# A change to a kernel

A Trainium2 kernel in Tile for eight cores. Each change is traced through the code before it is run; then its result is given, and at the end why.

## The inputs

From the reference program:

~~~python
D_MODEL = 1024
BATCH = 1
SEQ = 1024
DEPTH = 1
D_MIX = D_MODEL
SB_HEADS = 8
HEAD_DIM = 64
SB_WIDTH = SB_HEADS * HEAD_DIM
CONV_GROUPS = 8
CONV_WIDTH = D_MIX - SB_WIDTH
CONV_K = 3
SB_BLOCK = 128
N_KEYS = 128
N_EXPERTS = N_KEYS * N_KEYS
PEER_HEADS = 8
PEER_DK = 256
D_HALF = PEER_DK // 2
PEER_TOPK = 16
PEER_CHUNK = 128
EPS = 1e-6
kernel_name = "hymba_sb_conv_peer_block"
_drawn_inputs = setup_float32
def setup_float32(seed: int = 0) -> dict:
    key = jax.random.key(0)
    ks = jax.random.split(key, 14)
    f32 = jnp.float32
    nrm = lambda k, shape, s: jax.random.normal(k, shape, f32) * s
    gain = lambda k, shape: 1.0 + 0.02 * jax.random.normal(k, shape, f32)
    return {
        "x": jax.random.normal(ks[0], (BATCH, SEQ, D_MODEL), f32),
        "mix_norm_g": gain(ks[1], (DEPTH, D_MODEL)),
        "w_in": nrm(ks[2], (DEPTH, D_MODEL, 3 * SB_WIDTH + 3 * CONV_WIDTH), D_MODEL ** -0.5),
        "conv_w": nrm(ks[3], (DEPTH, CONV_K, CONV_WIDTH), 0.5),
        "conv_b": nrm(ks[4], (DEPTH, CONV_WIDTH), 0.02),
        "attn_out_g": gain(ks[5], (DEPTH, SB_WIDTH)),
        "conv_out_g": gain(ks[6], (DEPTH, CONV_WIDTH)),
        "w_out": nrm(ks[7], (DEPTH, D_MIX, D_MODEL), D_MIX ** -0.5),
        "ffn_norm_g": gain(ks[8], (DEPTH, D_MODEL)),
        "peer_wq": nrm(ks[9], (DEPTH, D_MODEL, PEER_HEADS * PEER_DK), D_MODEL ** -0.5),
        "peer_keys": nrm(ks[10], (DEPTH, 2, PEER_HEADS, N_KEYS, D_HALF), D_HALF ** -0.5),
        "peer_u": nrm(ks[11], (DEPTH, N_EXPERTS, D_MODEL), D_MODEL ** -0.5),
        "peer_v": nrm(ks[12], (DEPTH, N_EXPERTS, D_MODEL), 0.5),
        "final_norm_g": gain(ks[13], (D_MODEL,)),
    }
def setup_float32(seed=0):
    import zlib
    import numpy as np
    out = dict(_drawn_inputs(seed))
    spreads = {}
    factors = {}
    for name, (base, spread) in spreads.items():
        noise = np.random.default_rng([zlib.crc32(name.encode()), seed]).standard_normal(out[name].shape)
        drawn = base * np.exp(spread * noise) if base else spread * noise
        out[name] = __import__('jax').numpy.asarray(drawn.astype(out[name].dtype))
    for name, factor in factors.items():
        out[name] = (out[name] * factor).astype(out[name].dtype)
    return out
def setup_inputs():
    return {k: jnp.asarray(v).astype(jnp.bfloat16) for k, v in setup_float32(0).items()}
~~~

## The kernel

This version passes the check below. Lines that stand in the diff are not repeated here, as marked.

~~~python
import concourse.bass as bass
from concourse import mybir
ACT = mybir.ActivationFunctionType
OP = mybir.AluOpType
BF = mybir.dt.bfloat16
F32 = mybir.dt.float32
I32 = mybir.dt.int32
AX = mybir.AxisListType
GROUPS = [list(range(8))]
def input_shard_spec():
    return {
        "peer_u": (None, ("core_a", "core_b", "hbm"), None),
        "peer_v": (None, ("core_a", "core_b", "hbm"), None),
    }
def kernel(tc, ins, outs):
    nc = tc.nc
    x_d = ins["x"][0]
    w_in_d = ins["w_in"][0]
    w_out_d = ins["w_out"][0]
    wq_d = ins["peer_wq"][0]
    keys_d = ins["peer_keys"][0]
    u_d = ins["peer_u"][0]
    v_d = ins["peer_v"][0]
    out_d = outs[0][0]
    pid = nc.sync.partition_id()
    def exchange(out_ap, in_ap, **pat):
        with tc.collective(replica_groups=GROUPS, shared_outs=[out_ap], sems=1) as cc:
            (recv,) = cc.sems
            inc = cc.remote_dma_broadcast_einops(out_ap, in_ap, remote_sem=recv, **pat)
            cc.wait_inc(recv, inc, acquire=[out_ap])
    pers_cm = tc.sbuf_pool(name="pers", bufs=1)
    pers = pers_cm.__enter__()
    ps_cm = tc.psum_pool(name="psum", bufs=1)
    ps = ps_cm.__enter__()
    def mm_tile(shape=(128, 512), dt=F32):
        return ps.tile(list(shape), dt, name="mm", tag="mm", bufs=3)
    def ut_tile(shape=(128, 8, 128), dt=BF):
        return ps.tile(list(shape), dt, name="ut", tag="ut", bufs=2)
    def av_tile(shape=(128, 512), dt=F32):
        return ps.tile(list(shape), dt, name="av", tag="av", bufs=1)
    def w_tile(shape=(128, 512), dt=F32):
        return ps.tile(list(shape), dt, name="wps", tag="wps", bufs=2)
    def after(inst, target):
# ... lines 44 to 105 stand in the diff
        nc.vector.tensor_scalar(t[:rows], ms, scale, 1e-6, op0=OP.mult, op1=OP.add)
        nc.gpsimd.tensor_tensor(out=r[:rows], in0=t[:rows], in1=mhalf[:rows].to_broadcast([rows, ms.shape[1]]), op=OP.pow)
        return r
    mid_cm = tc.sbuf_pool(name="mid", bufs=1)
    mid = mid_cm.__enter__()
    wq = mid.tile([128, 8, 2048], BF, name="wq", offset=0)
    wout = mid.tile([128, 8, 1024], BF, name="wout", offset=32768)
    us_cm = tc.sbuf_pool(name="ustp", bufs=1, side="right", reuse_waits="tile")
    us = us_cm.__enter__()
    fc_cm = tc.sbuf_pool(name="frontC", bufs=1)
# ... lines 116 to 146 stand in the diff
        t = us.tile([128, 1024], BF, name="ust", tag="ust", bufs=12)
        nc.sync.dma_start(out=t[:], in_=u_v[j])
        ust.append(t)
    x_own = []
    for h in range(2):
        t = fc.tile([128, 512], BF, name=f"xown{h}")
# ... lines 153 to 163 stand in the diff
        nc.sync.dma_start(out=kraw[:, two::2, :], in_=keys_d[two].rearrange("h n d -> n h d"))
    wq_v = wq_d.rearrange("(c p) n -> p c n", p=128)
    def load_wq(c, target):
# ... lines 167 to 177 stand in the diff
    def keys_group(q):
        tp = ut_tile()
        for k in range(8):
            nc.tensor.transpose(tp[:, k, :], kraw[:, q * 8 + k, :], ident[:])
        nc.vector.tensor_copy(keysT[:, q * 8:(q + 1) * 8, :], tp[:])
    ms_cm = tc.manual_schedule(engines={mybir.EngineType.PE})
    ms_cm.__enter__()
    def warm(n):
# ... lines 186 to 200 stand in the diff
    rb = [fa.tile([128, 512], F32, name=f"rb{th}") for th in range(2)]
    def xtr(n):
        tp = ut_tile()
        for c in range(8):
            nc.tensor.transpose(tp[:, c, :], xt[n][:, c * 128:(c + 1) * 128], ident[:])
        nc.vector.tensor_copy(xT[:, :, n * 128:(n + 1) * 128], tp[:])
        junk = fa.tile([128, 1024], BF, name="junk", tag="junk", bufs=1)
        nc.scalar.activation(junk[:], xt[n][:], ACT.Square, accum_out=ssq[n // 4][:, n % 4:n % 4 + 1])
    def rows(th):
        r = rstd(ssq[th][:], 1.0 / 1024, 128)
        rhl = fa.tile([128, 8], BF, name="rhl", tag="rhl", bufs=2)
        nc.vector.tensor_copy(rhl[:, 0:4], r[:])
        nc.vector.tensor_tensor(out=rhl[:, 4:8], in0=r[:], in1=rhl[:, 0:4], op=OP.subtract)
        rTp = ut_tile([8, 128])
        nc.tensor.transpose(rTp[:], rhl[:], ident[:])
        rTs = fa.tile([8, 128], BF, name="rTs", tag="rTs", bufs=2)
        nc.vector.tensor_copy(rTs[:], rTp[:])
        rbp = w_tile()
        for k in range(4):
            nc.tensor.matmul(rbp[:, k * 128:(k + 1) * 128], lhsT=selr[:, k, :], rhs=rTs[:], start=True, stop=True)
        nc.scalar.copy(rb[th][:], rbp[:])
    def proj(th, g, mid=None):
        sl = slice(th * 512, (th + 1) * 512)
        p = mm_tile()
        for c in range(8):
            nc.tensor.matmul(p[:], lhsT=wS[:, c, g].rearrange("p a b -> p (a b)"), rhs=xT[:, c, sl], start=(c == 0), stop=(c == 7))
        if g == 0:
            nc.vector.scalar_tensor_tensor(qz[0:64, sl], p[0:64], 0.125, rb[th][0:64], op0=OP.mult, op1=OP.mult)
            nc.vector.tensor_tensor(out=pj[0][64:128, sl], in0=p[64:128], in1=rb[th][64:128], op=OP.mult)
        else:
            nc.vector.tensor_tensor(out=pj[g][:, sl], in0=p[:], in1=rb[th][:], op=OP.mult)
    qz = fc.tile([128, 1024], BF, name="qz")
    nc.gpsimd.memset(qz[64:128, :], 0.0)
    vt = fc.tile([128, 8, 2, 64], BF, name="vt")
    def vtr(th):
        vps = ut_tile([128, 4, 64])
        for k in range(4):
# ... lines 238 to 281 stand in the diff
                nc.vector.tensor_tensor(out=s_[:, c0:c0 + 128], in0=s_[:, c0:c0 + 128], in1=cmask[:], op=OP.mult)
            sp[h, j] = (s_, c0, diag)
            if j == nj - 1:
# ... lines 285 to 295 stand in the diff
        lp = mm_tile()
        nc.tensor.matmul(lp[:, c0:512], lhsT=kT[:, j * 128:(j + 1) * 128], rhs=qz[:, 512 * h + c0:512 * h + 512], start=True, stop=False)
        if j < 4 * h + 3:
            c1 = sp[h, j + 1][1]
            nc.tensor.matmul(lp[:, c1:512], lhsT=negones[:], rhs=S[h, j][:, c1:512], start=False, stop=False)
        nc.tensor.matmul(lp[:, c0:512], lhsT=negL[:], rhs=s_[:, c0:512], start=False, stop=True)
        at = fb.tile([128, 512], BF, name="at", tag="at", bufs=3)
        nc.scalar.activation(at[:, c0:512], lp[:, c0:512], ACT.Exp)
        if diag:
            nc.vector.tensor_tensor(out=at[:, c0:c0 + 128], in0=at[:, c0:c0 + 128], in1=cmask[:], op=OP.min)
        ats[h, j] = at
    avp = {}
    def av(h, j):
        s_, c0, diag = sp[h, j]
        if j == 4 * h + 3:
            avp[h] = av_tile()
            nc.tensor.matmul(avp[h][:], lhsT=negones[:], rhs=wsrc[:], start=True, stop=False)
        nc.tensor.matmul(avp[h][:, c0:512], lhsT=vt[:, j].rearrange("p a b -> p (a b)"), rhs=ats[h, j][:, c0:512], start=False, stop=(j == 0))
# ... lines 314 to 326 stand in the diff
        for r in range(8):
            for part in range(2):
                rows_ = slice(64 * part, 64 * part + 64)
                for dh in range(2):
                    nc.tensor.matmul(wps[part][64 * dh:64 * dh + 64, :], lhsT=rv[rows_, r, :], rhs=wout[rows_, r, dh * 512:(dh + 1) * 512], start=(r == 0), stop=(r == 7))
            if r == 1:
                for dh in range(2):
                    for r2_ in range(8):
                        nc.tensor.matmul(sps[64 * dh:64 * dh + 64], lhsT=sq[:, r2_, :], rhs=half2[:], start=(r2_ == 0), stop=(r2_ == 7))
        rr = rstd(sps[:], 1.0 / 512, 128)
        acc = x1[h]
        nc.vector.scalar_tensor_tensor(acc[:], wps[0][:], rr[:, 0:1], x_own[h][:], op0=OP.mult, op1=OP.add)
        nc.vector.scalar_tensor_tensor(acc[:], wps[1][:], rr[:, 1:2], acc[:], op0=OP.mult, op1=OP.add)
    xnf = [fb.tile([128, 512], F32, name="xnf", tag="xnf", bufs=1) for h in range(2)]
    def fnorm(h):
        acc = x1[h]
        junk2 = fb.tile([128, 512], BF, name="junk2", tag="junk2", bufs=1)
        ss2 = fb.tile([128, 1], F32, name="ss2", tag="ss2", bufs=2)
        nc.scalar.activation(junk2[:], acc[:], ACT.Square, accum_out=ss2[:])
        sp2 = ut_tile([128, 1], F32)
        nc.tensor.matmul(sp2[:], lhsT=pair[:], rhs=ss2[:], start=True, stop=True)
        r2 = rstd(sp2[:], 1.0 / 1024, 128)
        nc.vector.tensor_scalar(xnf[h][:], acc[:], r2[:, 0:1], None, op0=OP.mult)
    def xntr(h):
        tp = ut_tile([128, 4, 128], F32)
        for k in range(4):
            nc.tensor.transpose(tp[:, k, :], xnf[h][:, k * 128:(k + 1) * 128], identf[:])
# ... lines 354 to 438 stand in the diff
        for k in range(4):
            hc = g * 4 + k
            for h in range(2):
                for c in range(8):
                    nc.tensor.matmul(p[:, k, h * 64:(h + 1) * 64], lhsT=wq[:, c, hc * 128:(hc + 1) * 128], rhs=xnT[h][:, c, :], start=(c == 0), stop=(c == 7))
        nc.vector.tensor_copy(qTt[:, g * 4:(g + 1) * 4, :], p[:])
    def scores(g):
        p = ut_tile([128, 4, 128], F32)
        for k in range(4):
            hc = g * 4 + k
            nc.tensor.matmul(p[:, k, :], lhsT=qTt[:, hc, :], rhs=keysT[:, hc, :], start=True, stop=True)
        nc.vector.scalar_tensor_tensor(sci[:, g * 4:(g + 1) * 4, :], p[:].bitcast(I32), -128, ii[:].unsqueeze(1).to_broadcast([128, 4, 128]), op0=OP.bitwise_and, op1=OP.bitwise_or)
    qproj(0)
# ... lines 452 to 458 stand in the diff
    late_cm = tc.sbuf_pool(name="late", bufs=1, reuse_waits="tile")
    late = late_cm.__enter__()
    V = late.tile([128, 16, 1024], BF, name="V")
    v_v = v_d.rearrange("(j e) d -> e j d", e=128)
    for j in range(0, 16, 4):
        nc.sync.dma_start(out=V[:, j:j + 4, :], in_=v_v[:, j:j + 4, :])
    wrt = [late.tile([128, 8, 16, 32], BF, name="wr", tag="wr", bufs=2) for _ in range(4)]
    rt_cm = tc.sbuf_pool(name="routing", bufs=1, reuse_waits="tile")
    rtp_ = rt_cm.__enter__()
    ws = [rtp_.tile([128, 128, 32], BF, name="ws", tag="ws", bufs=2) for _ in range(4)]
    vals = rtp_.tile([128, 16, 16], F32, name="vals")
    for hc in range(16):
        nc.vector.max(out=vals[:, hc, 0:8], in_=sc[:, hc, :])
        nc.vector.match_replace(out=sc[:, hc, :], in_to_replace=vals[:, hc, 0:8], in_values=sc[:, hc, :], imm_value=-3.0e38)
        nc.vector.max(out=vals[:, hc, 8:16], in_=sc[:, hc, :])
    vv = vals[:].rearrange("p (h two) k -> p h two k", two=2)
    vi = rtp_.tile([128, 16, 16], I32, name="vi")
    nc.vector.tensor_single_scalar(vi[:], vals[:].bitcast(I32), 127, op=OP.bitwise_and)
    viv = vi[:].rearrange("p (h two) k -> p h two k", two=2)
    i1s = rtp_.tile([128, 8, 16], I32, name="i1s")
    nc.vector.tensor_single_scalar(i1s[:], viv[:, :, 0, :], 7, op=OP.logical_shift_left)
    cand = rtp_.tile([128, 8, 16, 16], F32, name="cand")
    ci2 = sc[:].rearrange("p x n -> p (x n)").bitcast(I32)
    ci4 = ci2.rearrange("p (h a b) -> p h a b", h=8, a=16)
    off = rtp_.tile([128, 16], F32, name="off")
    nc.vector.tensor_copy(off[:], vals[:, :, 3])
    vo = rtp_.tile([128, 16, 16], F32, name="vo")
    nc.vector.tensor_tensor(out=vo[:], in0=vals[:], in1=off[:].unsqueeze(2).to_broadcast([128, 16, 16]), op=OP.subtract)
    vov = vo[:].rearrange("p (h two) k -> p h two k", two=2)
    nc.vector.tensor_single_scalar(vov[:, :, 0, :], vov[:, :, 0, :], 1.0 / 64, op=OP.add)
    B4 = [128, 8, 16, 16]
    nc.vector.tensor_tensor(out=cand[:], in0=vov[:, :, 0, :].unsqueeze(3).to_broadcast(B4), in1=vov[:, :, 1, :].unsqueeze(2).to_broadcast(B4), op=OP.add)
    nc.vector.tensor_tensor(out=ci4, in0=i1s[:].unsqueeze(3).to_broadcast(B4), in1=viv[:, :, 1, :].unsqueeze(2).to_broadcast(B4), op=OP.bitwise_or)
    cf = cand[:].rearrange("p h a b -> p (h a b)").bitcast(I32)
    nc.vector.scalar_tensor_tensor(cf, cf, -16384, ci2, op0=OP.bitwise_and, op1=OP.bitwise_or)
    best = rtp_.tile([128, 8, 16], F32, name="best")
    for hh in range(8):
        cv = cand[:, hh].rearrange("p a b -> p (a b)")
        nc.vector.max(out=best[:, hh, 0:8], in_=cv)
        nc.vector.match_replace(out=cv, in_to_replace=best[:, hh, 0:8], in_values=cv, imm_value=-3.0e38)
        nc.vector.max(out=best[:, hh, 8:16], in_=cv)
    bi = best[:].bitcast(I32)
    r1i = rtp_.tile([128, 128], I32, name="r1i")
    r2i = rtp_.tile([128, 128], I32, name="r2i")
    bif = bi.rearrange("p h k -> p (h k)")
    nc.vector.tensor_scalar(r1i[:], bif, 7, 127, op0=OP.logical_shift_right, op1=OP.bitwise_and)
    nc.vector.tensor_single_scalar(r2i[:], bif, 127, op=OP.bitwise_and)
    rt = rtp_.tile([128, 3, 128], BF, name="rt")
    nc.vector.tensor_copy(rt[:, 0, :], r1i[:])
    nc.vector.tensor_copy(rt[:, 1, :], r2i[:])
    ex = rtp_.tile([128, 8, 16], F32, name="ex")
    nc.vector.tensor_tensor(out=ex[:], in0=best[:], in1=best[:, :, 0:1].to_broadcast([128, 8, 16]), op=OP.subtract)
    th_ = rtp_.tile([128, 8, 16], F32, name="th_")
    nc.scalar.activation(th_[:], ex[:], ACT.Tanh, scale=0.5)
    nc.vector.tensor_scalar(ex[:], th_[:], -1.0, 1.0, op0=OP.mult, op1=OP.add)
    nc.vector.reciprocal(ex[:], ex[:])
    nc.vector.scalar_tensor_tensor(ex[:], th_[:], 1.0, ex[:], op0=OP.add, op1=OP.mult)
    sm = rtp_.tile([128, 8], F32, name="sm")
    nc.vector.tensor_reduce(out=sm[:], in_=ex[:], axis=AX.X, op=OP.add)
    nc.vector.reciprocal(sm[:], sm[:])
    nc.vector.tensor_tensor(out=rt[:, 2, :].rearrange("p (h k) -> p h k", h=8), in0=ex[:], in1=sm[:].unsqueeze(2).to_broadcast([128, 8, 16]), op=OP.mult)
    rtp = ut_tile([128, 3, 128])
    for k in range(3):
        nc.tensor.transpose(rtp[:, k, :], rt[:, k, :], ident[:])
    rT = rtp_.tile([128, 3, 128], BF, name="rT")
    nc.vector.tensor_copy(rT[:], rtp[:])
    wr = []
    for q in range(4):
        for t16 in range(2):
            o2 = rtp_.tile([128, 128, 16], BF, name="o2", tag="o2", bufs=2)
            o1 = rtp_.tile([128, 128, 16], BF, name="o1", tag="o1", bufs=2)
            tsl = slice(q * 32 + t16 * 16, q * 32 + t16 * 16 + 16)
            col = lambda k: rT[:, k, tsl].unsqueeze(1).to_broadcast([128, 128, 16])
            nc.vector.tensor_tensor(out=o2[:], in0=iot[:], in1=col(1), op=OP.is_equal)
            nc.vector.tensor_tensor(out=o1[:], in0=iot[:], in1=col(0), op=OP.is_equal)
            nc.vector.tensor_tensor(out=o1[:], in0=o1[:], in1=col(2), op=OP.mult)
            for t4 in range(4):
                wp = w_tile([128, 4, 128])
                for k in range(4):
                    nc.tensor.matmul(wp[:, k, :], lhsT=o2[:, :, t4 * 4 + k], rhs=o1[:, :, t4 * 4 + k], start=True, stop=True)
                tb = t16 * 16 + t4 * 4
                nc.scalar.copy(ws[q][:, :, tb:tb + 4].rearrange("p i t -> p t i"), wp[:])
        wrq = wrt[q]
        exchange(wrq[:].rearrange("p r j t -> p r (j t)"), ws[q][:].rearrange("p (s j) t -> p s (j t)", s=8), rearrange="R p S x -> S p R x")
        wr.append(wrq)
# ... lines 544 to 550 stand in the diff
    for h in range(2):
        F = av_tile()
        for pp in range(4):
            pc = h * 4 + pp
            q, o = pc // 2, (pc % 2) * 16
            g3 = G[:, :, pc, :].rearrange("p j (r a) -> p j r a", r=8)
            nc.vector.tensor_tensor(out=g3, in0=g3, in1=wr[q][:, :, :, o:o + 16].rearrange("p r j a -> p j r a"), op=OP.mult)
            pb = tail.tile([128, 1024], BF, name="pb", tag="pb", bufs=2)
            for dh in range(2):
                dp = mm_tile()
                for j in range(16):
                    nc.tensor.matmul(dp[:], lhsT=G[:, j, pc, :], rhs=V[:, j, dh * 512:(dh + 1) * 512], start=(j == 0), stop=(j == 15))
                if dh == 0:
                    nc.scalar.copy(pb[:, 0:512], dp[:])
                else:
                    nc.vector.tensor_copy(pb[:, 512:1024], dp[:])
            rp = tail.tile([128, 1024], BF, name="rp", tag="rp", bufs=2)
            exchange(rp[:], pb[:], rearrange="R (S a) d -> S (R a) d")
            for dh in range(2):
                nc.tensor.matmul(F[64 * dh:64 * dh + 64, :], lhsT=sel[:, pp, :], rhs=rp[:, dh * 512:(dh + 1) * 512], start=(pp == 0), stop=(pp == 3))
        nc.vector.tensor_tensor(out=x1[h][:], in0=F[:], in1=x1[h][:], op=OP.add)
        junk3 = tail.tile([128, 512], BF, name="junk3", tag="junk3", bufs=2)
        ss3 = tail.tile([128, 1], F32, name="ss3", tag="ss3", bufs=2)
        nc.scalar.activation(junk3[:], x1[h][:], ACT.Square, accum_out=ss3[:])
        sp3 = ut_tile([128, 1], F32)
        nc.tensor.matmul(sp3[:], lhsT=pair[:], rhs=ss3[:], start=True, stop=True)
        r3 = rstd(sp3[:], 1.0 / 1024, 128)
        ob = tail.tile([128, 512], BF, name="ob", tag="ob", bufs=2)
        nc.vector.scalar_tensor_tensor(ob[:], x1[h][:], r3[:, 0:1], fg[:], op0=OP.mult, op1=OP.mult)
        og = tail.tile([128, 8, 512], BF, name="og", tag="og", bufs=2)
        exchange(og[:], ob[:], repeat="R p d -> S p R d")
        for dh in range(2):
# ... lines 583 to 588 stand in the diff
    pers_cm.__exit__(None, None, None)
~~~

## The check

Each version is built for the chip and then run in the instruction-level simulator with its race detector on. The run must end, and the outputs must be finite and agree with the reference within bounds. A version can fail by a data race, a semaphore race, a deadlock, NaN or inf, wrong values, a read of memory that it has not written, or a refusal by the build. The simulator fills memory that was never written with NaN and refuses most reads of bytes that still belong to an earlier tile. Tile gives a tile its slot at its first write; tiles of one tag take their slots in the order in which the code first writes them, while other ready work may be reordered; a deadlock over slots is found when the kernel is built.

## Change 1, to the kernel above

~~~diff
--- before.py
+++ after.py
@@ -44,62 +44,59 @@
         tc.add_manual_dep(inst.ins, target.ins.name, mybir.DependencyInfo(mybir.DependencyClass.Sync, mybir.DependencyReason.DATA), reason="order")
     ut_cm = tc.sbuf_pool(name="utp", bufs=1, side="right")
     utp = ut_cm.__enter__()
-    tmp_cm = tc.sbuf_pool(name="tmp", bufs=1, side="right")
-    tmp = tmp_cm.__enter__()
-    di = tmp.tile([128, 128], I32, name="di")
+    wsrc = pers.tile([128, 512], BF, name="wsrc")
+    nc.vector.memset(wsrc[:], 0.0)
+    negones = pers.tile([128, 128], BF, name="negones")
+    nc.vector.memset(negones[:], -1.0)
+    df = pers.tile([128, 128], F32, name="df")
+    di = ii = pers.tile([128, 128], I32, name="ii")
     nc.gpsimd.iota(di[:], [[1, 128]], base=0, channel_multiplier=-1)
-    df = tmp.tile([128, 128], F32, name="df")
     nc.vector.tensor_copy(df[:], di[:])
     ident = pers.tile([128, 128], BF, name="ident")
     nc.vector.tensor_single_scalar(ident[:], df[:], 0.0, op=OP.is_equal)
-    cmask = pers.tile([128, 128], BF, name="cmask")
-    nc.vector.tensor_single_scalar(cmask[:], df[:], 0.0, op=OP.is_gt)
-    negL = pers.tile([128, 128], BF, name="negL")
-    nc.vector.tensor_scalar(negL[:], df[:], 0.0, -1.0, op0=OP.is_le, op1=OP.mult)
-    negones = pers.tile([128, 128], BF, name="negones")
-    nc.vector.memset(negones[:], -1.0)
-    ii = pers.tile([128, 128], I32, name="ii")
-    nc.gpsimd.iota(ii[:], [[1, 128]], base=0, channel_multiplier=0)
-    iob = pers.tile([128, 128], BF, name="iob")
-    nc.vector.tensor_copy(iob[:], ii[:])
-    half2 = pers.tile([128, 2], BF, name="half2")
-    nc.vector.memset(half2[:], 0.0)
-    nc.vector.memset(half2[0:64, 0:1], 1.0)
-    nc.vector.memset(half2[64:128, 1:2], 1.0)
-    qscale = pers.tile([128, 1], F32, name="qscale")
-    nc.vector.memset(qscale[0:64, :], 0.125)
-    nc.vector.memset(qscale[64:128, :], 1.0)
     mhalf = pers.tile([128, 1], F32, name="mhalf")
     nc.vector.memset(mhalf[:], -0.5)
+    nc.gpsimd.iota(ii[:], [[1, 128]], base=0, channel_multiplier=0)
+    cmask = pers.tile([128, 128], BF, name="cmask")
+    negL = pers.tile([128, 128], BF, name="negL")
+    half2 = pers.tile([128, 2], BF, name="half2")
     pair = pers.tile([128, 128], F32, name="pair")
-    pr2 = tmp.tile([128, 128], F32, name="pr2")
-    nc.vector.tensor_single_scalar(pair[:], df[:], 0.0, op=OP.is_equal)
-    for off in (64.0, -64.0):
-        nc.vector.tensor_single_scalar(pr2[:], df[:], off, op=OP.is_equal)
-        nc.vector.tensor_tensor(out=pair[:], in0=pair[:], in1=pr2[:], op=OP.add)
     identf = pers.tile([128, 128], F32, name="identf")
-    nc.vector.tensor_single_scalar(identf[:], df[:], 0.0, op=OP.is_equal)
     iot = pers.tile([128, 128, 16], BF, name="iot")
-    nc.vector.tensor_copy(iot[:], iob[:].unsqueeze(2).to_broadcast([128, 128, 16]))
-    pmi = tmp.tile([128, 64], I32, name="pmi")
-    nc.gpsimd.iota(pmi[:], [[0, 64]], base=0, channel_multiplier=1)
-    nc.vector.tensor_single_scalar(pmi[:], pmi[:], 15, op=OP.bitwise_and)
-    pmf = tmp.tile([128, 64], F32, name="pmf")
-    nc.vector.tensor_copy(pmf[:], pmi[:])
-    iof = tmp.tile([128, 64], F32, name="iof")
-    nc.vector.tensor_copy(iof[:], ii[:, 0:64])
-    nc.vector.tensor_tensor(out=pmf[:], in0=iof[:], in1=pmf[:], op=OP.subtract)
     sel = pers.tile([128, 4, 64], BF, name="sel")
-    for pp in range(4):
-        nc.vector.tensor_single_scalar(sel[:, pp, :], pmf[:], 16.0 * pp, op=OP.is_equal)
-    tmp_cm.__exit__(None, None, None)
+    def consts_attention():
+        nc.vector.tensor_single_scalar(cmask[:], df[:], 0.0, op=OP.is_gt)
+        nc.vector.tensor_scalar(negL[:], df[:], 0.0, -1.0, op0=OP.is_le, op1=OP.mult)
+        nc.vector.memset(half2[:], 0.0)
+        nc.vector.memset(half2[0:64, 0:1], 1.0)
+        nc.vector.memset(half2[64:128, 1:2], 1.0)
+    def consts_late(tmp):
+        pr2 = tmp.tile([128, 128], F32, name="pr2")
+        nc.vector.tensor_single_scalar(pair[:], df[:], 0.0, op=OP.is_equal)
+        for off in (64.0, -64.0):
+            nc.vector.tensor_single_scalar(pr2[:], df[:], off, op=OP.is_equal)
+            nc.vector.tensor_tensor(out=pair[:], in0=pair[:], in1=pr2[:], op=OP.add)
+        iob = tmp.tile([128, 128], BF, name="iob")
+        nc.vector.tensor_copy(iob[:], ii[:])
+        nc.vector.tensor_copy(iot[:], iob[:].unsqueeze(2).to_broadcast([128, 128, 16]))
+        pmi = tmp.tile([128, 64], I32, name="pmi")
+        nc.gpsimd.iota(pmi[:], [[0, 64]], base=0, channel_multiplier=1)
+        nc.vector.tensor_single_scalar(pmi[:], pmi[:], 15, op=OP.bitwise_and)
+        pmf = tmp.tile([128, 64], F32, name="pmf")
+        nc.vector.tensor_copy(pmf[:], pmi[:])
+        iof = tmp.tile([128, 64], F32, name="iof")
+        nc.vector.tensor_copy(iof[:], ii[:, 0:64])
+        nc.vector.tensor_tensor(out=pmf[:], in0=iof[:], in1=pmf[:], op=OP.subtract)
+        for pp in range(4):
+            nc.vector.tensor_single_scalar(sel[:, pp, :], pmf[:], 16.0 * pp, op=OP.is_equal)
     UT = utp.tile([128, 16, 8, 128], BF, name="UT")
     xn_all = [utp.tile([128, 8, 8, 64], BF, name=f"xn_all{h}") for h in range(2)]
     xnT = [pers.tile([128, 8, 64], BF, name=f"xnT{h}") for h in range(2)]
     x1 = [pers.tile([128, 512], F32, name=f"x1_{h}") for h in range(2)]
     keysT = pers.tile([128, 16, 128], BF, name="keysT")
     fg = pers.tile([128, 512], BF, name="fg")
-    gT = pers.tile([128, 28], F32, name="gT")
+    gT = pers.tile([128, 24], F32, name="gT")
+    cT = pers.tile([128, 4], F32, name="cT")
     def rstd(ms, scale, rows):
         t = pers.tile([128, ms.shape[1]], F32, name="rs_t", tag="rs_t", bufs=4)
         r = pers.tile([128, ms.shape[1]], F32, name="rs_r", tag="rs_r", bufs=4)
@@ -116,31 +113,35 @@
     fc = fc_cm.__enter__()
     fa_cm = tc.sbuf_pool(name="frontA", bufs=1)
     fa = fa_cm.__enter__()
-    selr = fa.tile([8, 4, 128], BF, name="selr")
-    seltmp = fa.tile([8, 4], F32, name="seltmp")
-    nc.vector.tensor_tensor(out=seltmp[:], in0=identf[0:8, 0:4], in1=identf[0:8, 4:8], op=OP.add)
-    nc.vector.tensor_copy(selr[:], seltmp[:].unsqueeze(2).to_broadcast([8, 4, 128]))
+    graw = fc.tile([24, 128], BF, name="graw")
+    nc.scalar.dma_start(out=graw[0:8, :], in_=ins["mix_norm_g"][0].rearrange("(r f) -> r f", r=8))
+    nc.scalar.dma_start(out=graw[8:16, :], in_=ins["ffn_norm_g"][0].rearrange("(r f) -> r f", r=8))
+    nc.scalar.dma_start(out=graw[16:24, 0:64], in_=ins["attn_out_g"][0].rearrange("(r f) -> r f", r=8))
+    nc.scalar.dma_start(out=graw[16:24, 64:128], in_=ins["conv_out_g"][0].rearrange("(r f) -> r f", r=8))
+    craw = fc.tile([4, 128], BF, name="craw")
+    nc.gpsimd.memset(craw[:], 0.0)
     xt = []
     def load_x(n):
         t = mid.tile([128, 1024], BF, name=f"xt{n}", offset=2048 * n)
         nc.sync.dma_start(out=t[:], in_=x_d[n * 128:(n + 1) * 128, :])
         xt.append(t)
-    graw = fc.tile([28, 128], BF, name="graw")
-    nc.vector.memset(graw[:], 0.0)
     wS = fa.tile([128, 8, 3, 2, 64], BF, name="wS")
     w_in_v = w_in_d.rearrange("(c p) (s f) -> p c s f", p=128, s=6)
-    for n in range(4):
-        load_x(n)
-    nc.sync.dma_start(out=graw[0:8, :], in_=ins["mix_norm_g"][0].rearrange("(r f) -> r f", r=8))
-    nc.sync.dma_start(out=graw[8:16, :], in_=ins["ffn_norm_g"][0].rearrange("(r f) -> r f", r=8))
-    nc.sync.dma_start(out=graw[16:24, 0:64], in_=ins["attn_out_g"][0].rearrange("(r f) -> r f", r=8))
-    nc.sync.dma_start(out=graw[16:24, 64:128], in_=ins["conv_out_g"][0].rearrange("(r f) -> r f", r=8))
-    nc.sync.dma_start(out=graw[24:27, 64:128], in_=ins["conv_w"][0][:, bass.ds(pid * 64, 64)])
-    nc.sync.dma_start(out=graw[27:28, 64:128], in_=ins["conv_b"][:, bass.ds(pid * 64, 64)])
-    for s in (0, 3, 1, 4, 2, 5):
+    def load_w(s):
         nc.sync.dma_start(out=wS[:, :, s % 3, s // 3, :], in_=w_in_v[:, :, s, bass.ds(pid * 64, 64)])
+    load_x(0)
+    load_x(1)
+    load_w(0)
+    load_w(3)
+    load_x(2)
+    load_x(3)
+    for s in (1, 4, 2, 5):
+        load_w(s)
+    nc.sync.dma_start(out=craw[0:3, 64:128], in_=ins["conv_w"][0][:, bass.ds(pid * 64, 64)])
+    nc.sync.dma_start(out=craw[3:4, 64:128], in_=ins["conv_b"][:, bass.ds(pid * 64, 64)])
     for n in range(4, 8):
         load_x(n)
+    selr = fa.tile([8, 4, 128], BF, name="selr")
     u_v = u_d.rearrange("(j e) d -> j e d", e=128)
     ust = []
     def load_u(j):
@@ -153,11 +154,11 @@
         for dh in range(2):
             nc.sync.dma_start(out=t[64 * dh:64 * dh + 64, :], in_=x_d[bass.ds(pid * 64 + 512 * h, 64), dh * 512:(dh + 1) * 512])
         x_own.append(t)
-    for j in range(6):
+    for j in range(4):
         load_u(j)
     nc.sync.dma_start(out=wout[0:64], in_=w_out_d[0:512, :].rearrange("(r p) d -> p r d", p=64))
     nc.sync.dma_start(out=wout[64:128], in_=w_out_d[512:1024, :].rearrange("(r p) d -> p r d", p=64))
-    for j in range(6, 16):
+    for j in range(4, 16):
         load_u(j)
     kraw = us.tile([128, 16, 128], BF, name="kraw")
     for two in range(2):
@@ -167,11 +168,11 @@
         after(nc.sync.dma_start(out=wq[:, c, :], in_=wq_v[:, c, :]), target)
     for dh in range(2):
         nc.sync.dma_start(out=fg[64 * dh:64 * dh + 64, :], in_=ins["final_norm_g"][dh * 512:(dh + 1) * 512].unsqueeze(0).to_broadcast([64, 512]))
-    def ut_group(j):
+    def ut_group(j, eng="v"):
         tp = ut_tile()
         for c in range(8):
             nc.tensor.transpose(tp[:, c, :], ust[j][:, c * 128:(c + 1) * 128], ident[:])
-        if j % 2:
+        if eng == "a":
             nc.scalar.copy(UT[:, j], tp[:])
         else:
             nc.vector.tensor_copy(UT[:, j], tp[:])
@@ -186,15 +187,22 @@
         wt = av_tile()
         for k in range(n):
             nc.tensor.matmul(wt[:], lhsT=negones[:], rhs=wsrc[:], start=True, stop=True)
-    wsrc = fa.tile([128, 512], BF, name="wsrc")
-    nc.gpsimd.memset(wsrc[:], 0.0)
-    warm(10)
-    gps = ut_tile([128, 28])
-    nc.tensor.transpose(gps[:], graw[:], ident[0:28, 0:28])
-    nc.vector.tensor_copy(gT[:], gps[:])
+    def gains():
+        gps = ut_tile([128, 24])
+        nc.tensor.transpose(gps[:], graw[:], ident[0:24, 0:24])
+        nc.vector.tensor_copy(gT[:], gps[:])
+    def conv_gains():
+        gps = ut_tile([128, 4])
+        nc.tensor.transpose(gps[:], craw[:], ident[0:4, 0:4])
+        nc.vector.tensor_copy(cT[:], gps[:])
     g_mix, g_ffn, g_out = gT[:, 0:8], gT[:, 8:16], gT[:, 16:24]
-    for c in range(8):
-        nc.vector.tensor_scalar(wS[:, c], wS[:, c], g_mix[:, c:c + 1], None, op0=OP.mult)
+    def scale_w(g):
+        for c in range(8):
+            w = wS[:, c, g]
+            if g == 1:
+                nc.scalar.activation(w, w, ACT.Copy, scale=g_mix[:, c:c + 1])
+            else:
+                nc.vector.tensor_scalar(w, w, g_mix[:, c:c + 1], None, op0=OP.mult)
     xT = mid.tile([128, 8, 1024], BF, name="xT", offset=16384)
     pj = [fc.tile([128, 1024], BF, name=f"pj{g}") for g in range(3)]
     ssq = [fa.tile([128, 4], F32, name=f"ss{th}") for th in range(2)]
@@ -238,44 +246,48 @@
             n = 4 * th + k
             nc.tensor.transpose(vps[:, k, :], pj[2][0:64, n * 128:(n + 1) * 128], ident[0:64, 0:64])
         nc.scalar.copy(vt[:, 4 * th:4 * th + 4], vps[:].unsqueeze(2).to_broadcast([128, 4, 2, 64]))
-    for n in range(4):
-        xtr(n)
+    warm(8)
+    xtr(0)
+    xtr(1)
+    gains()
+    scale_w(0)
+    xtr(2)
+    xtr(3)
+    seltmp = fa.tile([8, 4], F32, name="seltmp")
+    nc.vector.tensor_single_scalar(identf[:], df[:], 0.0, op=OP.is_equal)
+    nc.vector.tensor_tensor(out=seltmp[:], in0=identf[0:8, 0:4], in1=identf[0:8, 4:8], op=OP.add)
+    nc.vector.tensor_copy(selr[:], seltmp[:].unsqueeze(2).to_broadcast([8, 4, 128]))
+    scale_w(1)
+    proj(0, 0)
     rows(0)
-    warm(8)
-    for g in range(3):
-        proj(0, g)
-        if g < 2:
-            xtr(4 + 2 * g)
-            xtr(5 + 2 * g)
+    scale_w(2)
+    proj(0, 1)
+    consts_attention()
+    proj(0, 2)
+    conv_gains()
     fb_cm = tc.sbuf_pool(name="frontB", bufs=1)
     fb = fb_cm.__enter__()
     send = fb.tile([128, 1024], BF, name="send")
     hi = slice(64, 128)
     u = fb.tile([128, 1026], BF, name="u")
-    y = fb.tile([128, 1024], F32, name="y")
     nc.vector.memset(u[hi, 0:2], 0.0)
     def conv(h):
         a, b = 512 * h, 512 * h + 512
+        y = fb.tile([128, 512], F32, name="y", tag="y", bufs=1)
         nc.vector.tensor_tensor(out=u[hi, a + 2:b + 2], in0=pj[1][hi, a:b], in1=pj[2][hi, a:b], op=OP.mult)
-        nc.gpsimd.tensor_scalar(y[hi, a:b], u[hi, a + 2:b + 2], gT[hi, 26:27], gT[hi, 27:28], op0=OP.mult, op1=OP.add)
-        nc.vector.scalar_tensor_tensor(y[hi, a:b], u[hi, a + 1:b + 1], gT[hi, 25:26], y[hi, a:b], op0=OP.mult, op1=OP.add)
-        nc.vector.scalar_tensor_tensor(y[hi, a:b], u[hi, a:b], gT[hi, 24:25], y[hi, a:b], op0=OP.mult, op1=OP.add)
-        nc.vector.tensor_tensor(out=send[hi, a:b], in0=y[hi, a:b], in1=pj[0][hi, a:b], op=OP.mult)
+        nc.gpsimd.tensor_scalar(y[hi], u[hi, a + 2:b + 2], cT[hi, 2:3], cT[hi, 3:4], op0=OP.mult, op1=OP.add)
+        nc.vector.scalar_tensor_tensor(y[hi], u[hi, a + 1:b + 1], cT[hi, 1:2], y[hi], op0=OP.mult, op1=OP.add)
+        nc.vector.scalar_tensor_tensor(y[hi], u[hi, a:b], cT[hi, 0:1], y[hi], op0=OP.mult, op1=OP.add)
+        nc.vector.tensor_tensor(out=send[hi, a:b], in0=y[hi], in1=pj[0][hi, a:b], op=OP.mult)
     kT = pj[1]
     sp, S = {}, {}
-    for h in range(2):
-        for j in range(4 * h + 3):
-            S[h, j] = fb.tile([128, 512], BF, name=f"S{h}_{j}") if j < 4 * h + 2 else None
-            if S[h, j] is not None and j >= 4 * h:
-                c0 = 128 * (j - 4 * h)
-                nc.gpsimd.memset(S[h, j][:, c0:c0 + 128], 0.0)
     def zs(h):
         nj = 4 * h + 4
         for j in reversed(range(nj)):
             c0 = max(0, 128 * j - 512 * h)
             zp = mm_tile()
             nc.tensor.matmul(zp[:, c0:512], lhsT=kT[:, j * 128:(j + 1) * 128], rhs=qz[:, 512 * h + c0:512 * h + 512], start=True, stop=True)
-            s_ = fb.tile([128, 512], BF, name=f"sp{h}_{j}")
+            s_ = fb.tile([128, 512], BF, name="sp", tag="sp", bufs=8)
             nc.scalar.activation(s_[:, c0:512], zp[:, c0:512], ACT.Softplus)
             diag = j >= 4 * h
             if diag:
@@ -285,11 +297,14 @@
                 S[h, j - 1] = s_
             elif j > 0:
                 prev = S[h, j]
-                if j == nj - 2:
-                    nc.vector.tensor_copy(S[h, j - 1][:, c0:c0 + 128], s_[:, c0:c0 + 128])
-                    nc.vector.tensor_tensor(out=S[h, j - 1][:, c0 + 128:512], in0=prev[:, c0 + 128:512], in1=s_[:, c0 + 128:512], op=OP.add)
-                else:
-                    nc.vector.tensor_tensor(out=S[h, j - 1][:, c0:512], in0=prev[:, c0:512], in1=s_[:, c0:512], op=OP.add)
+                nxt = fb.tile([128, 512], BF, name="S", tag="S", bufs=6)
+                e0 = c0
+                if diag:
+                    e0 = c0 + 128
+                    nc.vector.tensor_copy(nxt[:, c0:e0], s_[:, c0:e0])
+                if e0 < 512:
+                    nc.vector.tensor_tensor(out=nxt[:, e0:512], in0=prev[:, e0:512], in1=s_[:, e0:512], op=OP.add)
+                S[h, j - 1] = nxt
     ats = {}
     def logits(h, j):
         s_, c0, diag = sp[h, j]
@@ -314,13 +329,13 @@
     rvs = []
     def exch_o(h):
         nc.vector.tensor_copy(send[0:64, h * 512:(h + 1) * 512], avp[h][0:64])
-        rv = fb.tile([128, 8, 64], BF, name=f"rv{h}")
+        rv = fb.tile([128, 8, 64], BF, name="rv", tag="rv", bufs=1)
         exchange(rv[:], send[:, h * 512:(h + 1) * 512], rearrange="R p (S t) -> S p R t")
         rvs.append(rv)
     sqi = []
     def oproj(h):
         rv = rvs[h]
-        sq = fb.tile([128, 8, 64], BF, name="sq", tag="sq", bufs=2)
+        sq = fb.tile([128, 8, 64], BF, name="sq", tag="sq", bufs=1)
         sqi.append(nc.vector.tensor_tensor(out=sq[:], in0=rv[:], in1=rv[:], op=OP.mult))
         sps = ut_tile([128, 2], F32)
         wps = [w_tile() for _ in range(2)]
@@ -354,85 +369,89 @@
         nc.vector.tensor_tensor(out=xnT[h][:].rearrange("p (dh k) t -> p k dh t", dh=2), in0=tp[:].rearrange("p k (dh t) -> p k dh t", dh=2), in1=g_ffn.rearrange("p (dh k) -> p k dh", dh=2).unsqueeze(3).to_broadcast([128, 4, 2, 64]), op=OP.mult)
         exchange(xn_all[h][:], xnT[h][:], repeat="R p c i -> S p R c i")
     zs(0)
+    for n in range(4, 8):
+        xtr(n)
     rows(1)
-    proj(1, 0)
     vtr(0)
     logits(0, 3)
     logits(0, 2)
-    conv(0)
-    proj(1, 1)
+    proj(1, 0)
     av(0, 3)
     logits(0, 1)
     av(0, 2)
     logits(0, 0)
-    proj(1, 2)
+    conv(0)
+    proj(1, 1)
     av(0, 1)
     av(0, 0)
     exch_o(0)
+    for r in range(8):
+        nc.vector.tensor_scalar(wout[:, r, :], wout[:, r, :], g_out[:, r:r + 1], None, op0=OP.mult)
+    ut_group(0, "a")
+    proj(1, 2)
+    ut_group(1, "a")
     zs(1)
     vtr(1)
-    for j in range(3):
-        ut_group(j)
     conv(1)
-    for r in range(8):
-        nc.vector.tensor_scalar(wout[:, r, :], wout[:, r, :], g_out[:, r:r + 1], None, op0=OP.mult)
+    ut_group(2)
+    oproj(0)
+    for c in range(4):
+        load_wq(c, sqi[0])
+    ut_group(3)
     logits(1, 7)
     logits(1, 6)
+    consts_late(fa)
     av(1, 7)
     logits(1, 5)
     av(1, 6)
-    oproj(0)
-    for c in range(2):
-        load_wq(c, sqi[0])
     logits(1, 4)
     av(1, 5)
+    fnorm(0)
     logits(1, 3)
     av(1, 4)
     logits(1, 2)
-    fnorm(0)
+    xntr(0)
     av(1, 3)
     logits(1, 1)
     av(1, 2)
-    ut_group(3)
     logits(1, 0)
-    xntr(0)
+    ut_group(4)
     av(1, 1)
-    ut_group(4)
+    ut_group(5)
     av(1, 0)
     exch_o(1)
-    for j in range(5, 10):
-        ut_group(j)
+    for j in range(6, 13):
+        ut_group(j, "va"[j % 2])
     oproj(1)
-    for j in range(10, 14):
-        ut_group(j)
-    fnorm(1)
-    ut_group(14)
-    ut_group(15)
+    for c in range(4, 8):
+        load_wq(c, sqi[1])
+    for j in range(13, 16):
+        ut_group(j, "va"[j % 2])
     keys_group(0)
-    xntr(1)
     keys_group(1)
-    fb_cm.__exit__(None, None, None)
-    fa_cm.__exit__(None, None, None)
-    fc_cm.__exit__(None, None, None)
     us_cm.__exit__(None, None, None)
     gp_cm = tc.sbuf_pool(name="gp", bufs=1, side="right", reuse_waits="tile")
     gp = gp_cm.__enter__()
     G = gp.tile([128, 16, 8, 128], BF, name="G")
     def up(h, j):
         p = mm_tile()
-        first = None
         for c in range(8):
-            i = nc.tensor.matmul(p[:], lhsT=UT[:, j, c, :], rhs=xn_all[h][:, :, c, :], start=(c == 0), stop=(c == 7))
-            first = first or i
+            nc.tensor.matmul(p[:], lhsT=UT[:, j, c, :], rhs=xn_all[h][:, :, c, :], start=(c == 0), stop=(c == 7))
         nc.scalar.activation(G[:, j, 4 * h:4 * h + 4, :].rearrange("p q (r a) -> p r q a", r=8), p[:].rearrange("p (r q a) -> p r q a", r=8, q=4), ACT.Gelu_apprx_tanh)
-        return first
-    first_up = up(0, 0)
-    for c in range(2, 8):
-        load_wq(c, first_up)
-    for j in range(1, 5):
+    up(0, 0)
+    fnorm(1)
+    up(0, 1)
+    up(0, 2)
+    xntr(1)
+    for j in range(3, 6):
         up(0, j)
-    qTt = gp.tile([128, 16, 128], BF, name="qTt")
-    sc = gp.tile([128, 16, 128], F32, name="sc")
+    fb_cm.__exit__(None, None, None)
+    fa_cm.__exit__(None, None, None)
+    fc_cm.__exit__(None, None, None)
+    gq_cm = tc.sbuf_pool(name="gq", bufs=1, side="right", reuse_waits="tile")
+    gq = gq_cm.__enter__()
+    qTt = gq.tile([128, 16, 128], BF, name="qTt")
+    sc = gq.tile([128, 16, 128], F32, name="sc")
     sci = sc[:].bitcast(I32)
     def qproj(g):
         p = w_tile([128, 4, 128])
@@ -452,7 +471,7 @@
     for g in range(1, 4):
         qproj(g)
         scores(g - 1)
-    up(0, 5)
+    up(0, 6)
     scores(3)
     ms_cm.__exit__(None, None, None)
     mid_cm.__exit__(None, None, None)
@@ -544,7 +563,7 @@
     rt_cm.__exit__(None, None, None)
     for h in range(2):
         for j in range(16):
-            if h or j > 5:
+            if h or j > 6:
                 up(h, j)
     tail_cm = tc.sbuf_pool(name="tail", bufs=1, reuse_waits="tile")
     tail = tail_cm.__enter__()
@@ -583,6 +602,7 @@
             nc.sync.dma_start(out=out_d[h * 512:(h + 1) * 512, dh * 512:(dh + 1) * 512].rearrange("(r i) d -> i r d", r=8), in_=og[64 * dh:64 * dh + 64])
     tail_cm.__exit__(None, None, None)
     late_cm.__exit__(None, None, None)
+    gq_cm.__exit__(None, None, None)
     gp_cm.__exit__(None, None, None)
     ut_cm.__exit__(None, None, None)
     ps_cm.__exit__(None, None, None)
~~~

### Trace

1. Hunks in order.
   - Constants: `tmp` pool removed. `wsrc`, `df` and a shared `di = ii` move to `pers`. `qscale` is dropped. Other constants are filled by `consts_attention()` and `consts_late(tmp)`. `gT` shrinks to 24 columns and `cT` [128,4] is new.
   - Loads: `graw` [24,128] through the scalar queue, `craw` [4,128], `load_w(s)`, new load order, and `selr` filled later.
   - `ut_group(j, eng)` picks the copy engine by argument.
   - `gains`, `conv_gains` and `scale_w(g)`; g=1 is scaled on ScalarE.
   - Front sequence: new order of `xtr`, `gains`, `scale_w`, `proj` and `rows(0)`.
   - `conv`: `y` becomes one [128,512] tag. `sp` has 8 buffers and `S` has 6; the memsets of S are removed.
   - `rv` and `sq`: one buffer each.
   - Middle sequence: new order. `load_wq` follows `sqi[0]` (c 0–3) and `sqi[1]` (c 4–7). `up(0,0..6)` come early, and front pools close after `up(0,5)`.
   - `gq` pool for `qTt` and `sc`; `j > 6` in the late loop.

2. Shared `di = ii`. `iota(di)` writes base 0, multiplier -1; `tensor_copy(df[:], di[:])` reads it; then `iota(ii...)` with multiplier 0 overwrites the tile. Both names are one tile, so the overwrite is a write after a tracked read. `ident`, `cmask` and `negL` use `df`, while `scores` and `iob` use the later `ii`. This closes. `qscale` has no reader in any printed line.

3. Constants filled late: is any read first?
   - `cmask` and `negL`: filled by `consts_attention()` after `proj(0, 1)`; first read in `zs(0)` and `logits(0,3)`, later.
   - `half2`: first read in `oproj(0)`, later.
   - `pair`: filled by `consts_late(fa)` after `logits(1, 6)`; first read in `fnorm(0)`, after `av(1, 5)`.
   - `identf`: written before `seltmp`; `selr` is written before `rows(0)`.
   - `iot` and `sel` are read only in routing and the tail.
   All are written in time.

4. Gains. Rows 0–7, 8–15 and 16–23 of `graw` are written, the last eight in two column halves, so the [24,128] transpose reads only written bytes. `craw` is memset whole, then columns 64–127 are loaded. `cT` columns 0–2 are the taps and 3 the bias, matching the old 24–27. `conv_gains()` comes before `conv(0)`, and `gains()` before `scale_w(0)`. `scale_w(1)` uses an ACTIVATE Copy with a [128,1] scale; the Trainium skill's ScalarE page allows scale as a per-partition pointer.

5. The front sequence, walked for every operand of `proj(0, 0)`. The new order is `warm(8)`, `xtr(0)`, `xtr(1)`, `gains()`, `scale_w(0)`, `xtr(2)`, `xtr(3)`, selr, `scale_w(1)`, `proj(0, 0)`, `rows(0)`, `scale_w(2)`, `proj(0, 1)`.
   - The matmuls read `wS[:, c, 0]` (scaled) and `xT[:, c, 0:512]` (written by `xtr(0..3)`). Both are ready.
   - The evacuation for g == 0 is `scalar_tensor_tensor(qz[0:64, sl], p[0:64], 0.125, rb[th][0:64], ...)`, and then `pj[0][64:128, sl]` is formed from `p[64:128]` and `rb[th][64:128]`, with th = 0.
   - Who writes `rb[0]`? Its creation `rb = [fa.tile(...)...]` writes nothing. The only writer is `nc.scalar.copy(rb[th][:], rbp[:])` inside `rows(th)`, and the first call for th = 0 is `rows(0)`, one line after `proj(0, 0)`.
   - Could the parameter `mid=None` of `proj` delay the evacuation? The printed body never uses `mid`, and the call passes none.
   - Could reordering save it? Dependencies follow the code's access order, so this is a read followed by a write: `rows(0)` waits for the read rather than feeding it.
   - The passing code called `rows(0)` before its loop over `proj(0, g)`.
   So both vector instructions of `proj(0, 0)` read a tile with no earlier write. The later `rows(0)` repairs only `proj(0, 1)` and `proj(0, 2)`. For th = 1, `rows(1)` precedes `proj(1, 0)`, so only the first half is hit.

6. What that read would carry on: `qz[0:64, 0:512]` and `pj[0][64:128, 0:512]` take whatever `rb[0]` holds, and `qz` then feeds every logit of h = 0. Never-written memory is NaN in the simulator, so any propagation would be NaN, but the read itself comes first.

7. `S` and `sp` slots. With h=0 there are four `sp` tiles and two `S` tiles (S[0,1], S[0,0]). With h=1 there are eight `sp`: the first four take the remaining slots, and the last four need `sp` of h=0, whose readers `logits(0,3..0)` were emitted earlier. `S` needs six for h=1, two of them from h=0, already read. For h=1, j=6: c0 = 256, e0 = 384, copy 256–383 and add 384–511 from `sp[1,7]`. j=4: c0 = 0, e0 = 128. j=3: e0 = 0, full add. Each later read begins at `c1`, equal to the written start. This closes.

8. `rv` with one buffer: `oproj(0)` reads it before `exch_o(1)` is emitted, and `exchange` goes through `tc.collective` with `shared_outs`, which the two-slot `wr` and `rp` also rotate through. No cycle appears in the printed order. `at` never holds more than three live tiles in either sequence.

9. `wq` over `xt` and `xT`. Chunk c covers bytes 4096c to 4096c+4095. Chunks 0–3 lie on `xt0..7` (0–16383), 4–7 on `xT` (16384–32767). `sqi[0]` follows `rv0`, whose send follows av(0,0) on PE, which follows the transposes of `rows(1)`; these need the squares of `xt4..7`. So the readers of `xt` are done. `sqi[1]` follows av(1,0), which follows av(1,7) on PE, and av(1,7) needs `vtr(1)` and so `proj(1, 2)`. The last `xT` reader is done.

10. Remaining places: `up(0, 0..6)` precede the late loop with `j > 6`, so each j is computed once. `fnorm(1)` and `xntr(1)` come before `fb` closes, and `qproj(0)` follows `xntr(1)`. `ust` is consumed for all 16 j before `us` closes.

11. Weighing. One fault was found, and it holds on every schedule: `proj(0, 0)` reads `rb[0]` before `rows(0)` first writes it. It is met early, before any exchange. The forecast is a read of memory that was never written; NaN further on would be its consequence, and a builder refusal of a tile read before it has a slot is the less likely form.

Verdict before the run: it reads memory that it has not written, or goes out of bounds (chance of passing: 4 in 100).

### Result

The version read memory that it had not written, or went out of bounds.

~~~text
concourse.bass_interp.WorkerFailure: Worker process crashed during simulation: 1 (exit code 1), 2 (exit code 1), 3 (exit code 1), 4 (exit code 1), 5 (exit code 1), 6 (exit code 1), 7 (exit code 1), 8 (exit code 1)
Worker 1 raised RuntimeError: Attempt to read data for sbuf tensor rb0_236 (id: 69) accessed memory that's uninitialized
(The other workers' errors are in this exception's `raised`, and on stderr.)
~~~

## Trying a fix

Step 5 found this fault: `rb0_236` is the `rb[0]` that both vector evacuations of `proj(0, 0)` read, and the unwritten read stopped all eight workers. The repair tried puts `rows(0)` ahead of `proj(0, 0)`; the new front order otherwise stays.

~~~diff
--- before.py
+++ after.py
@@ -259,6 +259,6 @@
     nc.vector.tensor_copy(selr[:], seltmp[:].unsqueeze(2).to_broadcast([8, 4, 128]))
     scale_w(1)
+    rows(0)
     proj(0, 0)
-    rows(0)
     scale_w(2)
     proj(0, 1)
~~~

`rows(0)` needs `selr`, `ident`, `mhalf` and `ssq[0]`, all supplied before this point, `ident` and `mhalf` by the opening constants and the others by the `selr` fill and `xtr(0)` to `xtr(3)`, so `rb[0]` is written before its first read. The swap adds no tile, count or bytes. What remains is a fault that the early stop hid, such as one from the single `rv` slot across cores. The printed order shows none, so a pass is likely. Chance of passing: 84 in 100.

The patched version passed the check.

The run confirms that with `rows(0)` ahead of `proj(0, 0)` the build, the values and the race detector are clean; the patched version was not run on a chip. It cures the fault, not only the message. The tensor engine's queue now puts the row transpose and matmuls before the eight projection matmuls, which never needed `rb[0]`, so the change's placement of those matmuls first is given up. The try above says the read "stopped all eight workers"; all eight crashed, but only worker 1's message is printed.

## Why change 1 failed

A read emitted before the first write of its tile does not wait for that write; the write waits for the read instead. The rule comes from the code's order together with the message. The earlier kernel was safe because it called `rows(0)` before its `proj(0, g)` loop.

A chip would be harmed: the whole q projection of the first 512 positions on each core, and the conv gate beside it, would be multiplied by leftover SBUF bytes.

The trace in hindsight. Step 5 decided it, and it holds. Step 1 is inexact: it says the other constants are filled by `consts_attention()` and `consts_late(tmp)`, but `ident`, `negones` and `mhalf` are still filled at once, and `identf` is filled beside `seltmp`, as step 3 says; `ii` was in `pers` before the change too. Step 8 holds: `oproj(0)` is emitted before `exch_o(1)`, and the patched version keeps the single `rv` slot. Its mention of the two-slot `wr` and `rp` is true but is no ground for one slot. That `at` "never holds more than three live tiles" holds on recount: in the printed order at most two are live. Step 9's ordering of `wq` after the `xt` readers rests on the body of `load_wq`, which the diff prints as context: `after(nc.sync.dma_start(out=wq[:, c, :], in_=wq_v[:, c, :]), target)`. Tile orders this as well: of tiles placed by offset that overlap, it keeps the first writes in program order, each after the last use of the tiles written earlier on its bytes. The patched version keeps that order. Step 11's doubt, whether the builder would refuse the read, is settled: it built and stopped in simulation.

To carry over. When a change moves a helper call ahead of another, list every operand of the helper, those of its PSUM evacuation included, and find the call that first writes each. That first write must come before the read in the code; creating a tile does not write it.
